# A change to a kernel

A Trainium2 kernel in Tile. Each change is traced through the code before it is run; then its result is given, and at the end why.

## The inputs

From the reference program:

~~~python
D_MODEL = 2048
BATCH = 1
SEQ = 256
DEPTH = 2
CHUNK = 64
RET_HEADS = 8
RET_HEAD_DIM = D_MODEL // 16
RET_WIDTH = RET_HEADS * RET_HEAD_DIM
LRU_WIDTH = D_MODEL // 2
LRU_GROUPS = 16
LRU_GROUP_DIM = LRU_WIDTH // LRU_GROUPS
CONV_W = 4
LRU_C = 8.0
MIX_WIDTH = RET_WIDTH + LRU_WIDTH
IN_WIDTH = 4 * RET_WIDTH + 2 * LRU_WIDTH
D_FF = ((8 * D_MODEL // 3 + 255) // 256) * 256
ROPE_BASE = 10000.0
EPS = 1e-6
kernel_name = "hybrid_retention_rglru_swiglu"
_drawn_inputs = setup_inputs
def setup_inputs(seed: int = 0) -> dict:
    key = jax.random.key(seed)
    ks = jax.random.split(key, 20)
    f32 = jnp.float32
    def nrm(k, shape, scale):
        return jax.random.normal(k, shape, f32) * scale
    def gain(k, shape):
        return 1.0 + 0.02 * jax.random.normal(k, shape, f32)
    u = jax.random.uniform(ks[13], (DEPTH, LRU_WIDTH), f32, 0.9, 0.999)
    a0 = u ** (1.0 / LRU_C)
    lam = jnp.log(a0) - jnp.log1p(-a0)
    return {
        "x": nrm(ks[0], (BATCH, SEQ, D_MODEL), 1.0),
        "norm1_g": gain(ks[1], (DEPTH, D_MODEL)),
        "w_in": nrm(ks[2], (DEPTH, D_MODEL, IN_WIDTH), D_MODEL ** -0.5),
        "ret_gn_g": gain(ks[3], (DEPTH, RET_WIDTH)),
        "lru_conv_w": nrm(ks[4], (DEPTH, CONV_W, LRU_WIDTH), CONV_W ** -0.5),
        "lru_conv_b": nrm(ks[5], (DEPTH, LRU_WIDTH), 0.01),
        "lru_wa": nrm(ks[6], (DEPTH, LRU_GROUPS, LRU_GROUP_DIM, LRU_GROUP_DIM), LRU_GROUP_DIM ** -0.5),
        "lru_ba": nrm(ks[7], (DEPTH, LRU_WIDTH), 0.01),
        "lru_wx": nrm(ks[8], (DEPTH, LRU_GROUPS, LRU_GROUP_DIM, LRU_GROUP_DIM), LRU_GROUP_DIM ** -0.5),
        "lru_bx": nrm(ks[9], (DEPTH, LRU_WIDTH), 0.01),
        "lru_lambda": lam,
        "lru_norm_g": gain(ks[10], (DEPTH, LRU_WIDTH)),
        "w_out": nrm(ks[11], (DEPTH, MIX_WIDTH, D_MODEL), MIX_WIDTH ** -0.5),
        "norm2_g": gain(ks[12], (DEPTH, D_MODEL)),
        "ffn_w_gate": nrm(ks[14], (DEPTH, D_MODEL, D_FF), D_MODEL ** -0.5),
        "ffn_w_up": nrm(ks[15], (DEPTH, D_MODEL, D_FF), D_MODEL ** -0.5),
        "ffn_w_down": nrm(ks[16], (DEPTH, D_FF, D_MODEL), D_FF ** -0.5),
        "final_g": gain(ks[17], (D_MODEL,)),
    }
def setup_inputs(seed=0):
    import zlib
    import numpy as np
    out = dict(_drawn_inputs(seed))
    spreads = {}
    factors = {'ret_gn_g': 5.821,
     'lru_ba': 21.531,
     'lru_bx': 8.0,
     'lru_norm_g': 3.199,
     'norm2_g': 3.268,
     'final_g': 7.986}
    for name, (base, spread) in spreads.items():
        noise = np.random.default_rng([zlib.crc32(name.encode()), seed]).standard_normal(out[name].shape)
        drawn = base * np.exp(spread * noise) if base else spread * noise
        out[name] = __import__('jax').numpy.asarray(drawn.astype(out[name].dtype))
    for name, factor in factors.items():
        out[name] = (out[name] * factor).astype(out[name].dtype)
    return out
~~~

## The kernel

This version passes the check below. Lines that stand in the diff are not repeated here, as marked.

~~~python
import math
from contextlib import ExitStack
import numpy as np
import concourse.bass as bass
import concourse.tile as tile
from concourse import mybir
from concourse._compat import with_exitstack
from concourse.masks import make_identity
F32 = mybir.dt.float32
F32R = mybir.dt.float32r
AF = mybir.ActivationFunctionType
ALU = mybir.AluOpType
P = 128
T = 256
D = 2048
DEPTH = 2
KD = D // P
NH = 8
DK = 128
NL = 8
DFF = 5632
# ... lines 22 to 28 stand in the diff
    ("g1", DEPTH * KD),
    ("g2", DEPTH * KD),
    ("gn", DEPTH * NH),
    ("cw", DEPTH * 4 * NL),
    ("cb", DEPTH * NL),
    ("ba", DEPTH * NL),
    ("bx", DEPTH * NL),
    ("lam", DEPTH * NL),
    ("ng", DEPTH * NL),
    ("gf", KD),
):
    PARAMS[_name] = (_at, _n)
    _at += _n
NPAR = _at
class Ticks:
    def __init__(self):
        self.now = 0
        self.waiting = {}
    def after(self, n, fn):
        self.waiting.setdefault(self.now + n, []).append(fn)
    def tick(self):
        self.now += 1
        for fn in self.waiting.pop(self.now, []):
            fn()
    def drain(self):
        while self.waiting:
            self.tick()
class Unit:
    def __init__(self, src, width, blocks, done=None, begin=None):
        self.src, self.width, self.blocks = src, width, blocks
        self.done, self.begin = done, begin
        self.split_at = (0, 2)
@with_exitstack
def trunk(ctx: ExitStack, tc, a, out):
# ... lines 63 to 69 stand in the diff
    one_p = pool("one", 1)
    two_p = pool("two", 2)
# ... lines 72 to 88 stand in the diff
    units = []
    st = {}
    def pair(x_ap, scale=None):
        t = op_p.tile([P, 2, T], F32R, tag="op", name="op")
        if scale is None:
            S.activation(out=t[:, 0, :], in_=x_ap, func=AF.Copy)
            V.tensor_tensor(out=t[:, 1, :], in0=x_ap, in1=t[:, 0, :].bitcast(F32), op=ALU.subtract)
        else:
            S.activation(out=t[:, 0, :], in_=x_ap, func=AF.Copy, scale=scale)
            V.scalar_tensor_tensor(
                out=t[:, 1, :], in0=x_ap, scalar=scale, in1=t[:, 0, :].bitcast(F32),
# ... lines 100 to 124 stand in the diff
        def block(i):
            ks = order[i : i + 4]
            def run():
                if i == 0:
# ... lines 129 to 153 stand in the diff
            G.dma_start(out=c["d"], in_=a["decay"][h])
# ... lines 155 to 180 stand in the diff
            G.tensor_tensor(out=ve, in0=ve, in1=mhalf, op=ALU.pow)
            c["mv"], c["rs"] = mv, ve
            tk.after(2, normed)
        def normed():
            on = one_p.tile([P, 2, DK], F32, tag="on", name="on")
            for j in range(2):
                V.tensor_scalar(
                    out=on[:, j, :], in0=c["o"][:, j * DK : (j + 1) * DK],
                    scalar1=c["mv"][:, j, 0:1], scalar2=c["rs"][:, j : j + 1],
# ... lines 190 to 210 stand in the diff
        def x_begin():
            c["w"] = one_p.tile([P, 2, P], F32, tag="gw", name="gw")
            G.dma_start(out=c["w"], in_=a["gates"][l, n])
            c["x"] = tmp("xb", T + 3)
# ... lines 215 to 221 stand in the diff
            for j in range(3):
                V.scalar_tensor_tensor(
# ... lines 224 to 310 stand in the diff
                            hold["ps"] = [big_ps.tile([P, 512], F32, tag="big", name="v_ps") for _ in range(2)]
                        w = slice(kk * 512, (kk + 1) * 512)
                        x2 = st["h1", k]
                        for j in range(2):
                            t = slice(j * P, (j + 1) * P)
                            ps = hold["ps"][j]
                            PE.matmul(ps, lhsT=x2[:, 0, t], rhs=u.hi[:, w], start=k == 0, stop=False)
# ... lines 318 to 361 stand in the diff
                    rest()
                    first_done()
                u.blocks.insert(3, held)
                u.split_at = (4, 4)
            res.append(u)
        for t, (f0, nf) in enumerate(THIRDS):
# ... lines 368 to 380 stand in the diff
            for n in range(KD):
                def done(ps, n=n, t=t):
                    residual(n, ps)
                    if t == len(THIRDS) - 1:
# ... lines 385 to 478 stand in the diff
    ang = (np.arange(T, dtype=f)[:, None] * inv[None, :]).astype(f)
    cos, sin = np.cos(ang).T.astype(f), np.sin(ang).T.astype(f)
    rot = np.stack([np.concatenate([cos, cos]), np.concatenate([sin, -sin])], axis=1)
    log_g = np.log1p(-np.exp2(-5.0 - np.arange(NH)))
    n = np.arange(T)
    d = np.exp(log_g[:, None, None] * np.abs(n[:, None] - n[None, :]))
    d = d * (n[:, None] // CHUNK <= n[None, :] // CHUNK) * DK ** -0.5
    decay = np.concatenate([d[:, 0:128, :], d[:, 128:256, 128:256]], axis=2)
    return np.ascontiguousarray(rot, dtype=f), np.ascontiguousarray(decay, dtype=f)
def _columns(w, k0=0, nk=None):
    L, K, N = w.shape
    w = w.reshape(L, K // P, P, N // P, P)[:, k0 : (k0 + nk if nk else None)]
    w = w.transpose(0, 3, 2, 1, 4)
    return np.ascontiguousarray(w).reshape(L, N // P, P, -1)
def _lay_out(i):
    i = {k: np.asarray(v) for k, v in i.items()}
    a = {}
    a["x"] = np.ascontiguousarray(i["x"][0].reshape(T, KD, P).transpose(2, 1, 0))
    w = i["w_in"]
    R = NH * DK
    a["w_in"] = _columns(np.concatenate([w[:, :, : 2 * R], w[:, :, 3 * R :]], axis=2))
    v = w[:, :, 2 * R : 3 * R].reshape(DEPTH, 4, 4, P, 2, 512)
    a["w_v"] = np.ascontiguousarray(v.transpose(0, 4, 1, 3, 2, 5)).reshape(DEPTH, 2, 4, P, 2048)
    a["w_out"] = _columns(i["w_out"])
    a["w_gate"] = _columns(i["ffn_w_gate"])
    a["w_up"] = _columns(i["ffn_w_up"])
    for t, (f0, nf) in enumerate(THIRDS):
        a[f"w_down{t}"] = _columns(i["ffn_w_down"], f0, nf)
    g = np.zeros((DEPTH, NL, P, 2, P), np.float32)
    for j, name in enumerate(("lru_wa", "lru_wx")):
        for s in range(2):
            e = slice(64 * s, 64 * s + 64)
            g[:, :, e, j, e] = i[name][:, s::2]
    a["gates"] = g
    cols = {
        "g1": i["norm1_g"], "g2": i["norm2_g"], "gn": i["ret_gn_g"], "cw": i["lru_conv_w"],
        "cb": i["lru_conv_b"], "ba": i["lru_ba"], "bx": i["lru_bx"], "lam": i["lru_lambda"],
        "ng": i["lru_norm_g"], "gf": i["final_g"],
    }
    a["par"] = np.ascontiguousarray(np.concatenate([cols[k].reshape(-1, P) for k in PARAMS]).T)
    a["rot"], a["decay"] = _tables()
    return a
def kernel(**inputs):
    import concourse.bacc as bacc
    from concourse.bass_utils import run_bass_kernel_spmd
    nc = bacc.Bacc("TRN2", target_bir_lowering=False, num_devices=1)
    arrays = {f"in_{k}_dram": v for k, v in _lay_out(inputs).items()}
    aps = {
        k[3:-5]: nc.dram_tensor(k, v.shape, mybir.dt.from_np(v.dtype), kind="ExternalInput").ap()
        for k, v in arrays.items()
    }
    out = nc.dram_tensor("out_dram", (P, KD, T), F32, kind="ExternalOutput").ap()
    with tile.TileContext(nc) as tc:
        trunk(tc, aps, out)
    r = run_bass_kernel_spmd(nc, [arrays], core_ids=[0])
    got = np.asarray(r.results[0]["out_dram"])
    return np.ascontiguousarray(got.transpose(2, 1, 0)).reshape(1, T, D)
~~~

## The check

Each version is built for the chip and then run in the instruction-level simulator with its race detector on. The run must end, and the outputs must be finite and agree with the reference within bounds. A version can fail by a data race, a semaphore race, a deadlock, NaN or inf, wrong values, a read of memory that it has not written, or a refusal by the build. The simulator fills memory that was never written with NaN and refuses most reads of bytes that still belong to an earlier tile. Tile gives a tile its slot at its first write; tiles of one tag take their slots in the order in which the code first writes them, while other ready work may be reordered; a deadlock over slots is found when the kernel is built.

## Change 1, to the kernel above

~~~diff
--- before.py
+++ after.py
@@ -22,7 +22,9 @@
 NF = DFF // P
 CHUNK = 64
 EPS = 1e-6
-THIRDS = [(0, 16), (16, 16), (32, 12)]
+THIRDS = [(0, 15), (15, 15), (30, 14)]
+RAW = 3
+GELU = math.sqrt(2.0 / math.pi)
 PARAMS = {}
 _at = 0
 for _name, _n in (
@@ -63,7 +65,7 @@
     nc = tc.nc
     pool = lambda name, bufs, **k: ctx.enter_context(tc.tile_pool(name=name, bufs=bufs, **k))
     const = pool("const", 1)
-    raw_p = pool("raw", 4)
+    raw_p = pool("raw", RAW)
     hi_p = pool("whi", 3)
     lo_p = pool("wlo", 3)
     op_p = pool("ops", 32)
@@ -72,17 +74,19 @@
     big_ps = pool("big", 4, space=bass.MemoryType.PSUM)
     sm_ps = pool("sm", 4, space=bass.MemoryType.PSUM)
     V, S, G, PE = nc.vector, nc.scalar, nc.gpsimd, nc.tensor
+    TWO = {"mix", "sg", "low", "z", "la", "lw", "lg"}
     def tmp(tag, n=T, dtype=F32):
-        pool = two_p if tag in ("mix", "sg") else one_p
-        return pool.tile([P, n], dtype, tag=tag, name=tag)
+        return (two_p if tag in TWO else one_p).tile([P, n], dtype, tag=tag, name=tag)
+    def small():
+        return sm_ps.tile([P, 512], F32, tag="sm", name="sm_ps")
     par = const.tile([P, NPAR], F32, name="par")
     rot = const.tile([P, 2, T], F32, name="rot")
     ones = const.tile([P, P], F32, name="ones")
     ident = const.tile([P, P], F32, name="ident")
-    eps = const.tile([P, 1], F32, name="eps")
     mhalf = const.tile([P, 2], F32, name="mhalf")
-    n8sp = const.tile([P, DEPTH * NL], F32, name="n8sp")
-    X = [const.tile([P, T], F32, name=f"x{k}") for k in range(KD)]
+    n4sp = const.tile([P, DEPTH * NL], F32, name="n4sp")
+    hb = const.tile([P, 2, DEPTH * NL], F32, name="hb")
+    X = const.tile([P, KD, T], F32, name="x")
     def col(name, i):
         return par[:, PARAMS[name][0] + i : PARAMS[name][0] + i + 1]
     tk = Ticks()
@@ -100,25 +104,41 @@
                 op0=ALU.mult, op1=ALU.subtract,
             )
         return t
-    def inv_rms(acc, n, key):
-        ps = sm_ps.tile([P, 512], F32, tag="sm", name="ssum")
-        PE.matmul(ps[:, :T], lhsT=ones, rhs=acc, start=True, stop=True)
+    def sums(parts, n, key):
+        ps = small()
+        for j in range(2):
+            for i, x in enumerate(parts):
+                PE.matmul(ps[:, j : j + 1], lhsT=x[:, j * P : (j + 1) * P], rhs=ones[:, 0:1],
+                          start=i == 0, stop=i == len(parts) - 1)
+        rc = two_p.tile([P, 2], F32, tag="rc", name="rc")
+        V.tensor_scalar(out=rc, in0=ps[:, 0:2], scalar1=1.0 / n, scalar2=EPS, op0=ALU.mult, op1=ALU.add)
+        G.tensor_tensor(out=rc, in0=rc, in1=mhalf, op=ALU.pow)
+        st[key + "c"] = rc
+    def spread(key):
+        dg = one_p.tile([P, 2, P], F32, tag="dg", name="dg")
+        ps = small()
+        for j in range(2):
+            V.tensor_scalar(out=dg[:, j, :], in0=ident, scalar1=st[key + "c"][:, j : j + 1], scalar2=None, op0=ALU.mult)
+        for j in range(2):
+            PE.matmul(ps[:, j * P : (j + 1) * P], lhsT=ones, rhs=dg[:, j, :], start=True, stop=True)
+        return ps[:, :T]
+    def rows(key):
         rs = two_p.tile([P, T], F32, tag="rs", name="rs")
-        S.activation(out=rs, in_=ps[:, :T], func=AF.Sqrt, scale=1.0 / n, bias=eps)
-        V.reciprocal(out=rs, in_=rs)
+        S.activation(out=rs, in_=spread(key), func=AF.Copy)
         st[key] = rs
     def accumulate(key, x_ap, first):
         if first:
-            st[key] = two_p.tile([P, T], F32, tag="acc", name="acc")
+            st[key] = one_p.tile([P, T], F32, tag="acc", name="acc")
             S.activation(out=st[key], in_=x_ap, func=AF.Square)
         else:
             sq = tmp("sq")
             S.activation(out=sq, in_=x_ap, func=AF.Square)
             V.tensor_tensor(out=st[key], in0=st[key], in1=sq, op=ALU.add)
-    def mm3(ps, whi, wlo, x2, start, stop):
-        PE.matmul(ps, lhsT=whi, rhs=x2[:, 0, :], start=start, stop=False)
-        PE.matmul(ps, lhsT=whi, rhs=x2[:, 1, :], start=False, stop=False)
-        PE.matmul(ps, lhsT=wlo, rhs=x2[:, 0, :], start=False, stop=stop)
+    def joined_halves(ps):
+        low, z = tmp("low"), tmp("z")
+        S.activation(out=low, in_=ps[:, T : 2 * T], func=AF.Copy)
+        V.tensor_tensor(out=z, in0=ps[:, 0:T], in1=low, op=ALU.add)
+        return z
     def column_unit(src, n_k, operand, done, begin=None, order=None):
         u = Unit(src, n_k * P, [], begin=begin)
         order = order or list(range(n_k))
@@ -129,25 +149,32 @@
                     u.ps = big_ps.tile([P, 512], F32, tag="big", name="acc_ps")
                 for k in ks:
                     w = slice(k * P, (k + 1) * P)
-                    mm3(u.ps[:, :T], u.hi[:, w], u.lo[:, w], operand(k), k == order[0], k == order[-1])
+                    x2 = operand(k)
+                    PE.matmul(u.ps, lhsT=u.hi[:, w], rhs=x2.rearrange("p a t -> p (a t)"),
+                              start=k == order[0], stop=False)
+                    PE.matmul(u.ps[:, T : 2 * T], lhsT=u.lo[:, w], rhs=x2[:, 0, :],
+                              start=False, stop=k == order[-1])
             return run
         u.blocks += [block(i) for i in range(0, n_k, 4)]
-        u.done = (lambda: done(u.ps[:, :T])) if done else None
+        u.done = lambda: done(u.ps)
         return u
     def rotary(ps, name):
+        z = joined_halves(ps)
         t, u, o = tmp("rt"), tmp("ru"), tmp(name)
         c, s = st["rot"][:, 0, :], st["rot"][:, 1, :]
-        V.tensor_tensor(out=t, in0=ps, in1=c, op=ALU.mult)
-        V.tensor_tensor(out=u[0:64], in0=ps[64:128], in1=s[64:128], op=ALU.mult)
-        V.tensor_tensor(out=u[64:128], in0=ps[0:64], in1=s[0:64], op=ALU.mult)
+        V.tensor_tensor(out=t, in0=z, in1=c, op=ALU.mult)
+        V.tensor_tensor(out=u[0:64], in0=z[64:128], in1=s[64:128], op=ALU.mult)
+        V.tensor_tensor(out=u[64:128], in0=z[0:64], in1=s[0:64], op=ALU.mult)
         V.tensor_tensor(out=o, in0=t, in1=u, op=ALU.add)
         return o
     def head(l, h):
         c = {}
         def g_done(ps):
+            z = joined_halves(ps)
+            V.tensor_tensor(out=z, in0=z, in1=st["rs"], op=ALU.mult)
             c["g"] = tmp("sg")
-            V.tensor_tensor(out=c["g"], in0=ps, in1=st["rs"], op=ALU.mult)
-            S.activation(out=c["g"], in_=c["g"], func=AF.Silu)
+            S.activation(out=c["g"], in_=z, func=AF.Tanh, scale=0.5)
+            V.scalar_tensor_tensor(out=c["g"], in0=c["g"], scalar=1.0, in1=z, op0=ALU.add, op1=ALU.mult)
             tk.after(1, turned)
         def q_done(ps):
             c["d"] = tmp("dec", 384)
@@ -155,26 +182,31 @@
             c["q"] = rotary(ps, "qT")
         def k_done(ps):
             c["k"] = rotary(ps, "kT")
-            tk.after(1, scores)
+            tk.after(3, scores)
         def scores():
-            ps = sm_ps.tile([P, 512], F32, tag="sm", name="sc_ps")
+            ps = small()
             PE.matmul(ps[:, 0:256], lhsT=c["k"][:, 0:128], rhs=c["q"], start=True, stop=True)
             PE.matmul(ps[:, 256:384], lhsT=c["k"][:, 128:256], rhs=c["q"][:, 128:256], start=True, stop=True)
+            c["s_ps"] = ps
+            tk.after(1, decayed)
+        def decayed():
             c["s"] = tmp("sT", 384)
-            V.tensor_tensor(out=c["s"], in0=ps[:, :384], in1=c["d"], op=ALU.mult)
+            V.tensor_tensor(out=c["s"], in0=c["s_ps"][:, :384], in1=c["d"], op=ALU.mult)
             tk.after(2, weighted)
         def weighted():
             v = st["v"]
             e = slice(h * DK, (h + 1) * DK)
-            ps = sm_ps.tile([P, 512], F32, tag="sm", name="o_ps")
+            ps = small()
             PE.matmul(ps[:, 0:128], lhsT=c["s"][:, 0:128], rhs=v[:, 0, e], start=True, stop=True)
             PE.matmul(ps[:, 128:256], lhsT=c["s"][:, 128:256], rhs=v[:, 0, e], start=True, stop=False)
             PE.matmul(ps[:, 128:256], lhsT=c["s"][:, 256:384], rhs=v[:, 1, e], start=False, stop=True)
             c["o"] = ps
+            tk.after(1, moments)
+        def moments():
             bn = two_p.tile([P, 2, 6], F32, tag="bn", name="bn")
             mv = two_p.tile([P, 2, 2], F32, tag="mv", name="mv")
             for j in range(2):
-                V.bn_stats(out=bn[:, j, :], in_=ps[:, j * DK : (j + 1) * DK])
+                V.bn_stats(out=bn[:, j, :], in_=c["o"][:, j * DK : (j + 1) * DK])
                 V.bn_aggr(out=mv[:, j, :], in_=bn[:, j, :])
             ve = two_p.tile([P, 2], F32, tag="ve", name="ve")
             G.tensor_scalar(out=ve, in0=mv[:, :, 1], scalar1=EPS, scalar2=None, op0=ALU.add)
@@ -190,21 +222,24 @@
                     op0=ALU.subtract, op1=ALU.mult,
                 )
             c["on"] = on
-            tk.after(1, turned)
+            tk.after(2, turned)
         def turned():
             if "g" not in c or "on" not in c or "turned" in c:
                 return
             c["turned"] = True
-            ps = sm_ps.tile([P, 512], F32, tag="sm", name="t_ps")
+            ps = small()
             for j in range(2):
                 PE.transpose(ps[:, j * P : (j + 1) * P], c["on"][:, j, :], ident)
+            c["t_ps"] = ps
+            tk.after(1, gated)
+        def gated():
             m = tmp("mix")
             V.scalar_tensor_tensor(
-                out=m, in0=ps[:, :T], scalar=col("gn", l * NH + h), in1=c["g"],
+                out=m, in0=c["t_ps"][:, :T], scalar=col("gn", l * NH + h), in1=c["g"],
                 op0=ALU.mult, op1=ALU.mult,
             )
-            st["mix", l, h] = pair(m)
-        return g_done, q_done, k_done
+            st["mix", l, h] = pair(m, 0.5)
+        return q_done, k_done, g_done
     def lru(l, n):
         c = {}
         i = l * NL + n
@@ -215,7 +250,8 @@
             G.memset(c["x"][:, 0:3], 0.0)
         def x_done(ps):
             x = c["x"]
-            V.tensor_tensor(out=x[:, 3 : T + 3], in0=ps, in1=st["rs"], op=ALU.mult)
+            z = joined_halves(ps)
+            V.tensor_tensor(out=x[:, 3 : T + 3], in0=z, in1=st["rs"], op=ALU.mult)
             xc = tmp("xc")
             w = lambda j: col("cw", (l * 4 + j) * NL + n)
             S.activation(out=xc, in_=x[:, 3 : T + 3], func=AF.Identity, scale=w(3), bias=col("cb", i))
@@ -224,87 +260,92 @@
                     out=xc, in0=x[:, j : j + T], scalar=w(j), in1=xc, op0=ALU.mult, op1=ALU.add
                 )
             c["xc"] = xc
-            tk.after(2, gates)
+            tk.after(4, gates)
         def gates():
-            ps = sm_ps.tile([P, 512], F32, tag="sm", name="g_ps")
+            ps = small()
             for j in range(2):
                 PE.matmul(ps[:, j * T : (j + 1) * T], lhsT=c["w"][:, j, :], rhs=c["xc"], start=True, stop=True)
-            r, g, at, sq = tmp("lr"), tmp("li"), tmp("la"), tmp("lq")
-            S.activation(out=r, in_=ps[:, 0:T], func=AF.Sigmoid, bias=col("ba", i))
-            S.activation(out=g, in_=ps[:, T : 2 * T], func=AF.Sigmoid, bias=col("bx", i))
-            S.activation(out=at, in_=r, func=AF.Exp, scale=n8sp[:, i : i + 1])
-            S.activation(out=r, in_=r, func=AF.Tanh, scale=n8sp[:, i : i + 1])
-            S.activation(out=sq, in_=at, func=AF.Square)
-            c.update(r=r, g=g, a=at, sq=sq)
+            c["g_ps"] = ps
+            tk.after(1, decays)
+        def decays():
+            r, g, at, tl, w = tmp("lr"), tmp("lg"), tmp("la"), tmp("lt"), tmp("lw")
+            n4 = n4sp[:, i : i + 1]
+            S.activation(out=r, in_=c["g_ps"][:, 0:T], func=AF.Tanh, scale=0.5, bias=hb[:, 0, i : i + 1])
+            S.activation(out=g, in_=c["g_ps"][:, T : 2 * T], func=AF.Tanh, scale=0.5, bias=hb[:, 1, i : i + 1])
+            S.activation(out=at, in_=r, func=AF.Exp, scale=n4, bias=n4)
+            S.activation(out=tl, in_=r, func=AF.Tanh, scale=n4, bias=n4)
+            S.activation(out=w, in_=at, func=AF.Square)
+            c.update(t=tl, g=g, a=at, w=w)
             tk.after(2, inputs)
         def inputs():
-            V.scalar_tensor_tensor(out=c["sq"], in0=c["sq"], scalar=1.0, in1=c["r"], op0=ALU.add, op1=ALU.mult)
-            S.activation(out=c["sq"], in_=c["sq"], func=AF.Sqrt, scale=-1.0)
-            V.tensor_tensor(out=c["g"], in0=c["g"], in1=c["xc"], op=ALU.mult)
-            tk.after(1, scan)
+            V.scalar_tensor_tensor(out=c["w"], in0=c["w"], scalar=1.0, in1=c["t"], op0=ALU.add, op1=ALU.mult)
+            V.scalar_tensor_tensor(out=c["g"], in0=c["g"], scalar=1.0, in1=c["xc"], op0=ALU.add, op1=ALU.mult)
+            st.setdefault(("lru", l, n // 2), []).append((c["w"], scan))
+            if n % 2:
+                tk.after(1, roots)
+        def roots():
+            for w, then in st["lru", l, n // 2]:
+                S.activation(out=w, in_=w, func=AF.Sqrt, scale=-0.25)
+            for w, then in st["lru", l, n // 2]:
+                tk.after(1, then)
         def scan():
-            V.tensor_tensor(out=c["g"], in0=c["g"], in1=c["sq"], op=ALU.mult)
-            V.tensor_tensor_scan(out=c["r"], data0=c["a"], data1=c["g"], initial=0.0, op0=ALU.mult, op1=ALU.add)
-            c["h"] = c["r"]
-            joined()
+            V.tensor_tensor(out=c["g"], in0=c["g"], in1=c["w"], op=ALU.mult)
+            h = tmp("lr")
+            V.tensor_tensor_scan(out=h, data0=c["a"], data1=c["g"], initial=0.0, op0=ALU.mult, op1=ALU.add)
+            y = st["y", l, n]
+            V.scalar_tensor_tensor(out=y, in0=h, scalar=0.5, in1=y, op0=ALU.mult, op1=ALU.mult)
+            accumulate(("ya", l), y, n == 0)
+            if n == NL - 1:
+                tk.after(2, lambda: sums([st["ya", l]], NL * P, "yr"))
+                tk.after(4, lambda: rows("yr"))
+                for k in range(NL):
+                    tk.after(6 + k, lambda k=k: scaled(k))
         def y_done(ps):
+            z = joined_halves(ps)
             y = one_p.tile([P, T], F32, tag=f"y{n}", name="y")
-            V.tensor_tensor(out=y, in0=ps, in1=st["rs"], op=ALU.mult)
-            S.activation(out=y, in_=y, func=AF.Gelu_apprx_tanh)
-            c["y"] = y
-            tk.after(1, joined)
-        def joined():
-            if "h" not in c or "y" not in c or "joined" in c:
-                return
-            c["joined"] = True
-            y = c["y"]
-            V.tensor_tensor(out=y, in0=c["h"], in1=y, op=ALU.mult)
-            accumulate(("ya", l), y, n == 0)
             st["y", l, n] = y
-            if n == NL - 1:
-                tk.after(2, lambda: inv_rms(st["ya", l], NL * P, ("yr", l)))
-                for k in range(NL):
-                    tk.after(4 + k, lambda k=k: scaled(k))
+            V.tensor_tensor(out=y, in0=z, in1=st["rs"], op=ALU.mult)
+            c["y2"] = tmp("y2")
+            S.activation(out=c["y2"], in_=y, func=AF.Square)
+            tk.after(1, cubic)
+        def cubic():
+            y2 = c["y2"]
+            V.tensor_scalar(out=y2, in0=y2, scalar1=0.044715, scalar2=1.0, op0=ALU.mult, op1=ALU.add)
+            V.tensor_tensor(out=y2, in0=y2, in1=st["y", l, n], op=ALU.mult)
+            S.activation(out=y2, in_=y2, func=AF.Tanh, scale=GELU)
+            tk.after(1, gelu)
+        def gelu():
+            y = st["y", l, n]
+            V.scalar_tensor_tensor(out=y, in0=c["y2"], scalar=1.0, in1=y, op0=ALU.add, op1=ALU.mult)
         def scaled(k):
             m = tmp("mix")
             V.scalar_tensor_tensor(
-                out=m, in0=st["y", l, k], scalar=col("ng", l * NL + k), in1=st["yr", l],
+                out=m, in0=st["y", l, k], scalar=col("ng", l * NL + k), in1=st["yr"],
                 op0=ALU.mult, op1=ALU.mult,
             )
             st["mix", l, NH + k] = pair(m)
         return x_begin, x_done, y_done
+    def residual(k, ps):
+        V.tensor_tensor(out=X[:, k, :], in0=ps[:, T : 2 * T], in1=X[:, k, :], op=ALU.add)
+        V.tensor_tensor(out=X[:, k, :], in0=ps[:, 0:T], in1=X[:, k, :], op=ALU.add)
     def after_residual(k, nxt, gains):
-        if nxt is not None:
-            st[nxt, k] = pair(X[k], gains(k))
-            accumulate("xa", X[k], k == 0)
-            if k == KD - 1:
-                tk.after(2, lambda: inv_rms(st["xa"], D, "rs"))
-        else:
-            accumulate("xa", X[k], k == 0)
-            S.activation(out=X[k], in_=X[k], func=AF.Copy, scale=gains(k))
-    def residual(k, ps):
-        V.tensor_tensor(out=X[k], in0=ps, in1=X[k], op=ALU.add)
-    def layer_head(l):
-        def rotation():
-            r = one_p.tile([P, 2, T], F32, tag="rotl", name="rotl")
-            for j in range(2):
-                V.tensor_tensor(out=r[:, j, :], in0=rot[:, j, :], in1=st["rs"], op=ALU.mult)
-            st["rot"] = r
-            ps = sm_ps.tile([P, 512], F32, tag="sm", name="rc_ps")
-            for j in range(2):
-                PE.matmul(ps[:, j : j + 1], lhsT=st["rs"][0:1, j * P : (j + 1) * P], rhs=ones[0:1, 0:1], start=True, stop=True)
-            rc = two_p.tile([P, 2], F32, tag="rc", name="rc")
-            V.tensor_copy(out=rc, in_=ps[:, 0:2])
-            st["rc"] = rc
-            st["v"] = one_p.tile([P, 2, NH * DK], F32, tag="v", name="v")
-        return rotation
+        accumulate("xa", X[:, k, :], k == 0)
+        st[nxt, k] = pair(X[:, k, :], gains(k))
+        if k == KD - 1:
+            tk.after(2, lambda: sums([st["xa"]], D, "rs"))
+            tk.after(4, lambda: rows("rs"))
+    def rotation():
+        r = one_p.tile([P, 2, T], F32, tag="rotl", name="rotl")
+        for j in range(2):
+            V.tensor_tensor(out=r[:, j, :], in0=rot[:, j, :], in1=st["rs"], op=ALU.mult)
+        st["rot"] = r
     def v_units(l):
         res = []
         for g in range(2):
             hold = {}
             for s in range(4):
                 u = Unit(a["w_v"][l, g, s], 2048, [])
-                def block(kk, u=u, s=s, hold=hold, g=g):
+                def block(kk, u=u, s=s, hold=hold):
                     def run():
                         k = s * 4 + kk
                         if k == 0:
@@ -318,44 +359,43 @@
                             PE.matmul(ps, lhsT=x2[:, 0, t], rhs=u.lo[:, w], start=False, stop=False)
                             PE.matmul(ps, lhsT=x2[:, 1, t], rhs=u.hi[:, w], start=False, stop=k == KD - 1)
                     return run
+                def evacuate(hold=hold, g=g):
+                    if g == 0:
+                        st["v"] = one_p.tile([P, 2, NH * DK], F32, tag="v", name="v")
+                    for j in range(2):
+                        S.activation(
+                            out=st["v"][:, j, g * 512 : (g + 1) * 512], in_=hold["ps"][j],
+                            func=AF.Copy, scale=st["rsc"][:, j : j + 1],
+                        )
                 u.blocks = [block(kk) for kk in range(4)]
                 if s == 3:
-                    def done(hold=hold, g=g):
-                        for j in range(2):
-                            S.activation(
-                                out=st["v"][:, j, g * 512 : (g + 1) * 512], in_=hold["ps"][j],
-                                func=AF.Copy, scale=st["rc"][:, j : j + 1],
-                            )
-                    u.done = done
+                    u.done = lambda f=evacuate, g=g: tk.after(8, f) if g == 0 else f()
                 res.append(u)
         return res
+    REC_AFTER = [2, 3, 2, 3, 2, 3, 2]
     def layer_units(l):
         res = v_units(l)
-        rotation = layer_head(l)
-        res[0].begin = lambda: tk.after(5, rotation)
+        res[0].begin = lambda: tk.after(22, rotation)
         proj = lambda n, done, begin=None: column_unit(
             a["w_in"][l, n], KD, lambda k: st["h1", k], done, begin)
-        heads, rec = [], []
+        heads = []
         for h in range(NH):
-            g_done, q_done, k_done = head(l, h)
+            q_done, k_done, g_done = head(l, h)
             heads += [proj(h, q_done), proj(8 + h, k_done), proj(16 + h, g_done)]
+        heads[-4], heads[-3], heads[-2] = heads[-3], heads[-2], heads[-4]
         for n in range(NL):
             x_begin, x_done, y_done = lru(l, n)
-            rec.append([proj(24 + n, x_done, x_begin), proj(32 + n, y_done)])
-        for n in range(NL):
-            res += rec[n] + [heads.pop(0)]
-        res += heads
-        order = list(range(8, 16)) + list(range(8))
+            res += [proj(24 + n, x_done, x_begin), proj(32 + n, y_done)]
+            for _ in range(REC_AFTER[n] if n < NL - 1 else len(heads)):
+                res.append(heads.pop(0))
+        order = [0, 1, 2, 3, 4, 5, 6] + list(range(8, 16)) + [7]
         for n in range(KD):
             def done(ps, n=n):
                 residual(n, ps)
                 after_residual(n, "h2", lambda k: col("g2", l * KD + k))
-            u = column_unit(
-                a["w_out"][l, n], KD, lambda k: st["mix", l, k], done,
-                order=order,
-            )
+            u = column_unit(a["w_out"][l, n], KD, lambda k: st["mix", l, k], done, order=order)
             if n == 0:
-                first, rest, first_done = u, u.blocks.pop(), u.done
+                rest, first_done = u.blocks.pop(), u.done
                 u.done = None
             if n == 1:
                 def held(rest=rest, first_done=first_done):
@@ -368,13 +408,15 @@
             for f in range(f0, f0 + nf):
                 c = {}
                 def gate(ps, c=c):
+                    z = joined_halves(ps)
                     c["g"] = tmp("sg")
-                    V.tensor_tensor(out=c["g"], in0=ps, in1=st["rs"], op=ALU.mult)
-                    S.activation(out=c["g"], in_=c["g"], func=AF.Silu)
+                    V.tensor_tensor(out=z, in0=z, in1=st["rs"], op=ALU.mult)
+                    S.activation(out=c["g"], in_=z, func=AF.Silu)
                 def up(ps, c=c, f=f):
+                    z = joined_halves(ps)
                     m = tmp("mix")
-                    V.tensor_tensor(out=m, in0=ps, in1=st["rs"], op=ALU.mult)
-                    V.tensor_tensor(out=m, in0=m, in1=c["g"], op=ALU.mult)
+                    V.tensor_tensor(out=c["g"], in0=c["g"], in1=st["rs"], op=ALU.mult)
+                    V.tensor_tensor(out=m, in0=z, in1=c["g"], op=ALU.mult)
                     st["act", f] = pair(m)
                 res.append(column_unit(a["w_gate"][l, f], KD, lambda k: st["h2", k], gate))
                 res.append(column_unit(a["w_up"][l, f], KD, lambda k: st["h2", k], up))
@@ -385,94 +427,114 @@
                         if l + 1 < DEPTH:
                             after_residual(n, "h1", lambda k: col("g1", (l + 1) * KD + k))
                         else:
-                            after_residual(n, None, lambda k: col("gf", k))
+                            last(n)
                 res.append(column_unit(a[f"w_down{t}"][l, n], nf, lambda k, f0=f0: st["act", f0 + k], done))
         return res
+    def last(k):
+        if k < KD - 1:
+            accumulate("xa", X[:, k, :], k == 0)
+        else:
+            st["sq"] = tmp("sq")
+            V.tensor_tensor(out=st["sq"], in0=X[:, k, :], in1=X[:, k, :], op=ALU.mult)
+        S.activation(out=X[:, k, :], in_=X[:, k, :], func=AF.Copy, scale=col("gf", k))
     for l in range(DEPTH):
         units += layer_units(l)
-    AHEAD, SPLIT = 4, 2
     def load(n):
         if n < len(units):
             u = units[n]
             u.raw = raw_p.tile([P, 2048], F32, tag="raw", name="raw")
-            nc.sync.dma_start(out=u.raw[:, : u.width], in_=u.src)
-    def split(n, part):
+            for q in range(4 if n == 0 else 1):
+                w = slice(q * 512, (q + 1) * 512) if n == 0 else slice(0, u.width)
+                if n == 0:
+                    nc.sync.dma_start(out=X[:, q, :], in_=a["x"][:, q])
+                nc.sync.dma_start(out=u.raw[:, w], in_=u.src[:, w])
+    def split(n, part, parts=2):
         if n >= len(units):
             return
         u = units[n]
         if part == 0:
             u.hi = hi_p.tile([P, 2048], F32R, tag="whi", name="whi")
             u.lo = lo_p.tile([P, 2048], F32R, tag="wlo", name="wlo")
-        w = slice(part * u.width // 2, (part + 1) * u.width // 2)
+        w = slice(part * u.width // parts, (part + 1) * u.width // parts)
         S.activation(out=u.hi[:, w], in_=u.raw[:, w], func=AF.Copy)
         V.tensor_tensor(out=u.lo[:, w], in0=u.raw[:, w], in1=u.hi[:, w].bitcast(F32), op=ALU.subtract)
+        if part == parts - 1:
+            load(n + RAW)
+    i0, nl = PARAMS["lam"]
+    sp = [const.tile([P, nl], F32, name=f"sp{j}") for j in range(4)]
+    def softplus():
+        lam = par[:, i0 : i0 + nl]
+        V.tensor_scalar(out=sp[0], in0=lam, scalar1=-1.0, scalar2=None, op0=ALU.mult)
+        V.tensor_tensor(out=sp[1], in0=sp[0], in1=lam, op=ALU.max)
+        S.activation(out=sp[1], in_=sp[1], func=AF.Exp, scale=-1.0)
+        V.tensor_scalar(out=sp[2], in0=sp[1], scalar1=2.0, scalar2=None, op0=ALU.add)
+        V.reciprocal(out=sp[2], in_=sp[2])
+        V.tensor_tensor(out=sp[1], in0=sp[1], in1=sp[2], op=ALU.mult)
+        V.tensor_tensor(out=sp[2], in0=sp[1], in1=sp[1], op=ALU.mult)
+        V.memset(sp[3], 1.0 / 17.0)
+        for j in range(15, 0, -2):
+            V.tensor_tensor(out=sp[3], in0=sp[3], in1=sp[2], op=ALU.mult)
+            V.tensor_scalar(out=sp[3], in0=sp[3], scalar1=1.0 / j, scalar2=None, op0=ALU.add)
+        V.tensor_tensor(out=sp[3], in0=sp[3], in1=sp[1], op=ALU.mult)
+        V.tensor_scalar(out=sp[0], in0=sp[0], scalar1=0.0, scalar2=None, op0=ALU.max)
+        V.scalar_tensor_tensor(out=sp[3], in0=sp[3], scalar=2.0, in1=sp[0], op0=ALU.mult, op1=ALU.add)
+        V.tensor_scalar(out=n4sp, in0=sp[3], scalar1=-4.0, scalar2=None, op0=ALU.mult)
+        for j, name in enumerate(("ba", "bx")):
+            b0 = PARAMS[name][0]
+            V.tensor_scalar(out=hb[:, j, :], in0=par[:, b0 : b0 + nl], scalar1=0.5, scalar2=None, op0=ALU.mult)
     with tc.manual_schedule():
-        G.dma_start(out=par, in_=a["par"])
-        nc.sync.dma_start(out=X[0], in_=a["x"][:, 0])
+        S.dma_start(out=par, in_=a["par"])
         load(0)
-        for k in range(1, KD):
-            S.dma_start(out=X[k], in_=a["x"][:, k])
-        G.dma_start(out=rot, in_=a["rot"])
-        for n in range(1, AHEAD):
-            load(n)
+        for n in range(1, 4):
+            nc.sync.dma_start(out=X[:, 4 * n : 4 * n + 4, :], in_=a["x"][:, 4 * n : 4 * n + 4])
+            if n < RAW:
+                load(n)
+        S.dma_start(out=rot, in_=a["rot"])
         V.memset(ones, 1.0)
-        V.memset(eps, EPS)
         V.memset(mhalf, -0.5)
         make_identity(nc, ident)
-        i0, n = PARAMS["lam"]
-        lam = par[:, i0 : i0 + n]
-        sp = [const.tile([P, n], F32, name=f"sp{j}") for j in range(4)]
-        def softplus():
-            V.tensor_scalar(out=sp[0], in0=lam, scalar1=-1.0, scalar2=None, op0=ALU.mult)
-            V.tensor_tensor(out=sp[1], in0=sp[0], in1=lam, op=ALU.max)
-            S.activation(out=sp[1], in_=sp[1], func=AF.Exp, scale=-1.0)
-            V.tensor_scalar(out=sp[2], in0=sp[1], scalar1=2.0, scalar2=None, op0=ALU.add)
-            V.reciprocal(out=sp[2], in_=sp[2])
-            V.tensor_tensor(out=sp[1], in0=sp[1], in1=sp[2], op=ALU.mult)
-            V.tensor_tensor(out=sp[2], in0=sp[1], in1=sp[1], op=ALU.mult)
-            V.memset(sp[3], 1.0 / 17.0)
-            for j in range(15, 0, -2):
-                V.tensor_tensor(out=sp[3], in0=sp[3], in1=sp[2], op=ALU.mult)
-                V.tensor_scalar(out=sp[3], in0=sp[3], scalar1=1.0 / j, scalar2=None, op0=ALU.add)
-            V.tensor_tensor(out=sp[3], in0=sp[3], in1=sp[1], op=ALU.mult)
-            V.tensor_scalar(out=sp[0], in0=sp[0], scalar1=0.0, scalar2=None, op0=ALU.max)
-            V.scalar_tensor_tensor(out=sp[3], in0=sp[3], scalar=2.0, in1=sp[0], op0=ALU.mult, op1=ALU.add)
-            V.tensor_scalar(out=n8sp, in0=sp[3], scalar1=-8.0, scalar2=None, op0=ALU.mult)
-        split(0, 0)
-        for k in range(KD):
-            st["h1", k] = pair(X[k], col("g1", k))
-            if k == 3:
-                split(0, 1)
-            if k == 9:
-                split(1, 0)
-        split(1, 1)
-        xa = two_p.tile([P, T], F32, tag="acc", name="acc")
-        G.tensor_tensor(out=xa, in0=X[0], in1=X[0], op=ALU.mult)
+        def operands(n, q):
+            split(n, q, 4)
+            k = 4 * n + q
+            st["h1", k] = pair(X[:, k, :], col("g1", k))
+        for q in range(4):
+            operands(0, q)
+        xa = one_p.tile([P, T], F32, tag="acc", name="acc")
+        G.tensor_tensor(out=xa, in0=X[:, 0, :], in1=X[:, 0, :], op=ALU.mult)
         for k in range(1, KD):
             sq = tmp("sq")
-            G.tensor_tensor(out=sq, in0=X[k], in1=X[k], op=ALU.mult)
+            G.tensor_tensor(out=sq, in0=X[:, k, :], in1=X[:, k, :], op=ALU.mult)
             G.tensor_tensor(out=xa, in0=xa, in1=sq, op=ALU.add)
-        tk.after(12, lambda: inv_rms(xa, D, "rs"))
-        tk.after(13, layer_head(0))
-        tk.after(14, softplus)
-        units[0].begin = None
+        tk.after(19, lambda: sums([xa], D, "rs"))
+        tk.after(21, lambda: rows("rs"))
+        tk.after(27, softplus)
         for n, u in enumerate(units):
-            load(n + AHEAD)
             if u.begin:
                 u.begin()
             for b, block in enumerate(u.blocks):
-                for part in range(2):
-                    if b == u.split_at[part]:
-                        split(n + SPLIT, part)
+                if n < 3:
+                    operands(n + 1, b)
+                else:
+                    for part in range(2):
+                        if b == u.split_at[part]:
+                            if n == 3:
+                                split(4, part)
+                            split(n + 2, part)
                 block()
                 tk.tick()
             if u.done:
                 u.done()
         tk.drain()
-        inv_rms(st["xa"], D, "rs")
+        sums([st["xa"], st["sq"]], D, "rs")
+        ps = spread("rs")
+        rs = two_p.tile([P, T], F32, tag="rs", name="rs")
+        S.activation(out=rs, in_=ps, func=AF.Copy)
         for k in range(KD):
-            (G if k % 4 == 3 else V).tensor_tensor(out=X[k], in0=X[k], in1=st["rs"], op=ALU.mult)
-            (nc.sync if k % 2 == 0 else S).dma_start(out=out[:, k], in_=X[k])
+            if k % 4 == 3:
+                G.tensor_tensor(out=X[:, k, :], in0=X[:, k, :], in1=rs, op=ALU.mult)
+            else:
+                V.tensor_tensor(out=X[:, k, :], in0=X[:, k, :], in1=ps, op=ALU.mult)
+            (nc.sync if k % 2 == 0 else S).dma_start(out=out[:, k], in_=X[:, k, :])
 def _tables():
     f = np.float32
     inv = (f(1.0) / (f(10000.0) ** (np.arange(0, DK, 2, dtype=f) / f(DK)))).astype(f)
~~~

### Trace

1. Hunks in order.
- THIRDS becomes 15/15/14; `RAW = 3`; `raw_p` 4→3 slots.
- `TWO` tags, `small()`; `eps` removed; `n4sp`, `hb`; `X` becomes one tile.
- `sums`, `spread`, `rows` replace `inv_rms`; "acc" moves to `one_p`; `joined_halves` ("low", "z").
- `column_unit` uses a full 512-column "big" bank.
- `rotary`, `head`: new stages, Silu through Tanh.
- `lru`: tanh gates, tags lr/lg/la/lt/lw/y2, `roots`, `c["w"]` reassigned.
- `residual`, `after_residual`, `rotation`; delayed `evacuate`.
- New unit order, `order`, FFN, `last`.
- `load`/`split`, prologue, tick delays, epilogue.

2. Bank accumulation. The first matmul writes 512 fp32 columns with `start=True`; the `u.lo` matmul adds into columns 256:512. The Trainium skill, PSUM — Partial Sum Buffer, says a start clears the bits of the whole bank and a write sets those of its columns, so every later matmul adds. In `sums`, group j=0 ends before j=1 starts, and only bits are cleared, so column 0 keeps its data.

3. Operands. `joined_halves` and `residual` read one PSUM input each. In `rotary`, `z[64:128]` with `s[64:128]` share a start partition, as do the `[0:64]` pair. GpSimd touches `rc`, `mhalf`, `rs`, `X` among others, all SBUF; the epilogue gives `ps` to V and S only. Does `z[64:128]` into `u[0:64]` break a rule? The Trainium skill, VectorE: DVE Perf Modes, has the compiler compare the inputs' start partitions, which agree.

4. Arithmetic. (tanh(z/2)+1)·z is 2·silu, undone by `pair(m, 0.5)`. exp(n4·r+n4) = exp(−8·sp·σ). `w` = (a²+1)·tanh(log a) = a²−1 ≤ 0; `Sqrt` at −0.25 gives half of sqrt(1−a²), cancelling the doubled gate. The `0.5` in `scan` cancels the doubled gelu. In `up`, `rs` moves onto `g`; same product. `rc` = (Σ/n+EPS)^−0.5, and ones·diag spreads token j·128+p into column j·128+p.

5. `c["w"]`: `gates` reads the weights, `decays` then rebinds it; `inputs` and `scan` want the new tile. Each `lru` has its own `c`.

6. Ticks, layer 0; four per unit, delay 0 meaning none. v units end at 32. `sums` 19, `rows` 21, `rotation` 22 (`begin` at tick 0), `evacuate` g=0 at 16+8=24, `softplus` 27, first `decays` at 36+5=41. Every name exists before use. Layer 1, base B: `after_residual(15)` gives `sums` B+2, `rows` B+4, before B+22 and B+24. "big": g0 holds two banks until 24, g1 two until `f()` at 32; x0 writes after that, four of four.

7. Unit ends. Heads list ends q6, k6, q7, k7, g6, g7. x0 36, y0 40, q0 44, k0 48, x1 52, y1 56, g0 60, q1 64, k1 68, x2 72, y2 76, g1 80, q2 84, x3 88, y3 92, k2 96, g2 100, q3 104, x4 108, y4 112, k3 116, g3 120, x5 124, y5 128, q4 132, k4 136, g4 140, x6 144, y6 148, q5 152, k5 156, x7 160, y7 164, g5 168, q6 172, k6 176, q7 180, k7 184, g6 188, g7 192. REC_AFTER sums to 17, leaving 7.

8. Head stages from k end E: scores E+3, decayed E+4, weighted E+6, moments E+7, normed E+9, `turned` E+11 or g+1. One-slot "qT" and "dec": k0 48 reads at 51/52, q1 64. k2 96 reads at 99/100, q3 104. k6 176 reads at 179/180; tick 180 fires `decayed` before `u.done()` of q7 writes "dec", so the read is traced first.

9. One-slot "on": normed0 57, turned0 61, normed1 77; turned1 81, normed2 105; turned2 107, normed3 125; turned3 127, normed4 145; turned4 147, normed5 165; turned5 169, normed6 185; turned6 189, normed7 193; turned7 195, gated7 196. Each read precedes the next write. "sg": g5 168, g6 188, g7 192 needs g5's slot, freed at 170.

10. LRU stages from x end E: gates E+4, decays E+5, inputs E+7; odd n roots E+8, scans E+9. One-slot "xc" is last read at E+7, next x is 16 or more later. "gw": x1 begins at 48, gates0 was 40. "lg", "la", "lw": n=0 written 41, n=1 57, scans 61, n=2 77; two slots suffice. "lr": r0 41 and r1 57 are read only inside `decays`; at 61 h0 is written and read, then h1. Pairs (2,3): scans 97, decays4 113; (4,5): 133, decays6 149; (6,7): 169. gelu1 at 58 precedes 61; gelu7 166 precedes 169. `sums` 171, `rows("yr")` 173, `scaled` 175..182.

11. "rs", two slots: "rs" and "yr" live together; `g_done` of g7 reads `st["rs"]` at 192; the next "rs" comes after w_out. "rc": `rsc` is last read at 32; `yrc` 171. One-slot "acc": `xa` read at 19, ya 61 to 171, next xa later.

12. "sm", four banks. Busiest stretch: o5 162–165, g7 164–165, t5 169–170, `sums` 171, `spread` 173, s6 179, o6 182–185, s7 187–188, t6 189, o7 190–193. Never more than four.

13. w_out. Unit 0 starts at 192 with three blocks: mix 0–3, then 4,5,6,8 at 193 (mix6 made at 190), then 9–12; ends at 195. Unit 1: three blocks, `held` at 198 needs mix7 (196), then its last block. Its split falls at b=4. "whi" with 3 slots: unit 0 splits w_out2 while w_out0 and w_out1 are live; w_out3 is split after `held` frees w_out0.

14. "op", 32 slots. h1 16 plus mix up to 15 before 192 is 31; h1 frees as g7 reads. h2,0 at 198 makes 17, up to 32 at h2,15, by which time mix is all read. FFN: 16+15, then the acts are freed by w_down before the next third; last third 14 acts plus 16 h1 with h2 dead. Width 15·128/2 = 960, even halves; blocks 4,4,4,3 keep `split_at` 0 and 2 reachable.

15. Raw loads. `load(0..2)` in the prologue; last quarter of split 0 loads 3; n=0,1,2 split units 1,2,3 by quarters, loading 4,5,6. Block b of unit n<4 reads quarter b and `h1[4n+b]`, both made one unit earlier. At n=3, b=0: `split(4,0)`, `split(5,0)`; hi live 3,4,5, with hi2's readers already traced. raw5 came from `split(2,3)`. At b=2, `load(7)`, `load(8)` each follow the last read of the freed slot. `load(0)` writes X[0:4]; the rest by n=1..3.

16. Epilogue. `last(15)` squares into "sq" before the in-place gain; `sums` adds both parts. S and V both read the `spread` bank; the tile's dependency tracking must serialise them, and how `tc.manual_schedule()` treats that is not printed.

17. Space per partition, KiB. raw 24, hi 24, lo 24, ops 64, X 16, rot 2, ones and ident 1, par about 1: 156. two: seven tags ×2 =14, rs 2, small tags under 1: 17. one: acc, sq, rt, ru, qT, kT, on, gw, xb, xc, lr, lt, y2, dg ≈14; dec, sT 3; y 8; rotl 2; v 8: 35. Total ≈208, against about 208 usable by the Trainium skill, SBUF — State Buffer. In bytes: par 288·4=1152; sp, n4sp, hb, mhalf ≈ 416–500; const ≈ 21,100; big pools 139,264; two 16,384+≈384; one 35,840+32; total ≈213,000 against about 208 KiB. Old kernel: raw 32, const about equal, two 8 plus small, one 33 (lr, li, la, lq, no acc, dg, y2): 144+20.6+8.3+33 ≈ 206. Growth is about 2 KiB.

18. Exact sum with 32-byte padding. const: 1152+2048+512+512+32+64+128+16384+256 = 21,088. two: 16,384 + rc 64, bn 128, mv 64, ve 64 = 16,704. one: 35,840, xb 1036→1056, so 35,872. Total 212,928, which is 64 bytes under 208 KiB. Unpadded is smaller still; any temporary in `make_identity` is not printed.

19. Weighing. No ordering, slot or value fault follows from the printed lines. The riskiest point is SBUF space, closed by `RAW = 3` with 64 bytes to spare; next is "dec" at tick 180, closed by `tk.tick()` preceding `u.done()`. The forecast is a pass, with a build refusal the main alternative.

Verdict before the run: it passes the check (chance of passing: 62 in 100).

### Result

The version deadlocked.

~~~text
DeadlockException: Deadlock detected!
Tile y2_1233 (needed by I-1234, InstActivation from kernel.py::309) is waiting for a slot of tag 'y2' (without tag= or offset=, a tile's tag is its name) of pool 'one' (bufs=1); all of that tag's slots are held by y_1231.
Tile raw_1275 (needed by I-1276, InstDMACopy from kernel.py::450) is waiting for a slot of tag 'raw' (without tag= or offset=, a tile's tag is its name) of pool 'raw' (bufs=3); all of that tag's slots are held by raw_1081, raw_1137, raw_1197.
If the tiles on a line above must be live at the same time, raise bufs= for their tag or give some of them another tag.
  line 593, in kernel: with tile.TileContext(nc) as tc:
~~~

## Trying a fix

The first message line says y2_1233 waits for tag 'y2' of pool 'one' (bufs=1), held by y_1231. In `y_done`, `tag=f"y{n}"` becomes "y2" at n=2, and the change adds `tmp("y2")`, whose tag is also "y2" in `one_p`. The square reads `y`, and `gelu` updates `y` later, so both must be live: one slot cannot serve them. The second line is a consequence: raw_1275 waits for a split whose ScalarE copy stands behind I-1234 in queue order. The repair chosen here parts the tags. A new tag adds 1 KiB to a nearly full SBUF; "rt" adds none. The square lives from unit end Y to Y+2, and `rotary` finishes with "rt" in one call at unit ends, at least four ticks away. No other generated tag collides.

~~~diff
--- before.py
+++ after.py
@@ -306,5 +306,5 @@
             st["y", l, n] = y
             V.tensor_tensor(out=y, in0=z, in1=st["rs"], op=ALU.mult)
-            c["y2"] = tmp("y2")
+            c["y2"] = tmp("rt")
             S.activation(out=c["y2"], in_=y, func=AF.Square)
             tk.after(1, cubic)
~~~

At n=2, `y` alone holds tag "y2", while the square takes "rt" after the preceding rotary calls are traced and gives it back at `gelu`, before the next one, so neither waits on a later use. Space stays at that of the failing version; a recount of par gives 240 columns, and the total is near 211,700 bytes against about 212,800. The remaining risk is a later slot or value fault that this deadlock hid, or unprinted temporaries. A pass is more likely. Chance of passing: 82 in 100.

The patched version passed the check.

The pass confirms that the shared "y2" tag was the fault and that no other fault shown by the check lay behind it; the patched version was not run on a chip. It measures neither the space total nor the tick distances. The patch cures the fault and keeps all of the change. It gives up one overlap: the square and `rotary`'s `t` now share one "rt" slot, so each waits for the other's last use.

## Why change 1 failed

In this kernel a tag has as many slots as its pool's `bufs`, and a slot passes on only after the last use of the tile in it. An instruction whose input holds the one slot that its output needs can therefore never start. In the kernel before the change, Gelu ran in place on `y` and no other tile carried a tag "y2", so `f"y{n}"` did no harm there.

On a chip. The build stops while the instructions are being ordered, so no program exists and nothing reaches a chip.

The trace in hindsight. Step 10 went wrong by omission. Step 1 listed "tags lr/lg/la/lt/lw/y2", but step 10 traced xc, gw, lg, la, lw and lr and never "y2". On the `y` path it only noted "gelu1 at 58 precedes 61; gelu7 166 precedes 169". Step 17 then counted "lt, y2, dg" and "y 8" as separate slots, assuming the tags were distinct. Expanding `f"y{n}"` for n = 0..7 against `tmp("y2")`, three lines below it and in the same pool, shows the clash. Step 19's "No ordering, slot or value fault" was therefore false.

Steps 17 and 18 also miscount space. `PARAMS` sums to 240 columns, so `par` is 960 bytes, not "288·4=1152". The shared tag removes another 1,024 bytes. By the same padding, the failing version comes to 211,712 bytes with about 1,100 spare, not 64, and the patched version to the same, since "rt" already had its slot. Step 17's "one 33" for the old kernel is 34 KiB by the same list, so the change adds almost no space, not "about 2 KiB". Space was ranked as the main risk on wrong figures.

Step 9's "turned7 195, gated7 196" and step 13's "mix7 (196)" are also wrong, without harm: at tick 193 `normed` sets `c["on"]` before the `turned` queued by `g_done` at 192 runs, so `turned` acts at 193 and `gated` at 194.

To carry over. When a change adds a tag to a pool, expand every formatted tag of that pool (such as `f"y{n}"`) over its loop range and compare the strings. Where two match, count the tiles live at once against `bufs`, including the input and output of a single instruction.
